# A change to a kernel

A Trainium2 kernel in raw Bass. Each change is traced through the code before it is run; then its result is given, and at the end why.

## The inputs

From the reference program:

~~~python
D_MODEL = 1024
BATCH = 1
SEQ = 256
DEPTH = 2
D_MIX = D_MODEL
CONV_W = D_MIX // 4
CONV_K = 31
POOL_W = D_MIX // 4
POOL_WINDOWS = (2, 4, 8, 16)
POOL_G = 4
POOL_GW = POOL_W // POOL_G
HEAD_DIM = 64
ATTN_W = D_MIX // 2
N_HEADS = ATTN_W // HEAD_DIM
IDX_HEADS = 4
IDX_DIM = 64
TOPK_MAX = 256
Q_BLOCK = 128
ROPE_THETA = 10000.0
PLE_DIM = 256
EPS = 1e-6
SPLITS = (CONV_W, CONV_W, CONV_W,
          POOL_W, POOL_W,
          ATTN_W, ATTN_W, ATTN_W, ATTN_W,
          IDX_HEADS * IDX_DIM, IDX_DIM, IDX_HEADS)
D_IN = 3 * CONV_W + 2 * POOL_W + 4 * ATTN_W + IDX_HEADS * IDX_DIM + IDX_DIM + IDX_HEADS
CTX_LEN = 256
GRID_W = 64
NEG_INF = -1e30
GLA_HEADS = 6
GLA_DK = 32
GLA_DV = 64
GLA_LOWRANK = 16
GLA_TAU = 16.0
GLA_CHUNK = 16
ROPE_BASE = 10000.0
SC_WIDTH = 256
SC_GROUPS = 4
NA_HEADS = 6
NA_DH = 64
NA_WIN_ROWS = 8
NA_WIN_COLS = 16
FFN_DIM = 2816
GLA_QK = GLA_HEADS * GLA_DK
GLA_V = GLA_HEADS * GLA_DV
NA_W = NA_HEADS * NA_DH
_drawn_inputs = setup_inputs
def setup_inputs(seed=0):
    out = dict(first_inputs(seed))
    for name, value in second_inputs(seed + 1).items():
        if name != "x":
            out[name + "_2"] = value
    return out
def setup_inputs(seed=0):
    import zlib
    import numpy as np
    out = dict(_drawn_inputs(seed))
    spreads = {}
    factors = {'conv_dw_b': 4.73,
     'conv_ln_b': 8.0,
     'conv_pw_b': 5.814,
     'pool_b': 6.271,
     'gla_wg2_fw_2': 2.916,
     'gla_bg_fw_2': 8.0,
     'gla_wg2_bw_2': 2.872,
     'gla_bg_bw_2': 8.0,
     'gla_norm_g_2': 6.386,
     'sc_conv_b_2': 8.0,
     'na_rpb_2': 64.0,
     'ffn_conv_b_2': 7.119,
     'norm_ffn_g_2': 2.962}
    for name, (base, spread) in spreads.items():
        noise = np.random.default_rng([zlib.crc32(name.encode()), seed]).standard_normal(out[name].shape)
        drawn = base * np.exp(spread * noise) if base else spread * noise
        out[name] = __import__('jax').numpy.asarray(drawn.astype(out[name].dtype))
    for name, factor in factors.items():
        out[name] = (out[name] * factor).astype(out[name].dtype)
    return out
~~~

## The kernel

This version passes the check below. Parts that the changes do not touch are left out, as marked.

~~~python
from contextlib import ExitStack
import numpy as np
import concourse.bass as bass
from concourse import mybir
F32 = mybir.dt.float32
F32R = mybir.dt.float32r
ALU = mybir.AluOpType
ACT = mybir.ActivationFunctionType
AX_X = mybir.AxisListType.X
P = 128
T = 256
TC = 512
TT = T // P
D = 1024
KS = D // P
DEPTH = 2
UNIT = 1024
EPS = 1e-6
CONV_W, CONV_K, POOL_W = 256, 31, 256
POOL_WINDOWS = (2, 4, 8, 16)
HD, NH1 = 64, 8
IDXH = 4
# ... lines 23 to 26 left out
Z1 = {n: TILES1.index(n) for n in TILES1}
# ... lines 28 to 33 left out
NAH = 6
FFN = 2816
FT = FFN // P
# ... lines 37 to 41 left out
Z2 = {n: TILES2.index(n) for n in TILES2}
NZ2 = len(TILES2)
LAT_ONLY = ("nq", "r", "scb", "scc", "scx")
VW = 384
def param_columns():
    cols, at = {}, 0
    def add(name, n):
# ... lines 49 to 64 left out
ROW_U = 4
ROW_TILES = 12
def unit_widths():
    w, plain = [], []
    def add(widths):
        w.extend(widths)
        plain.extend([False] * len(widths))
    def rows(n):
        w.extend([UNIT] * (n * ROW_U))
        plain.extend([True] * (n * ROW_U))
    for _ in range(DEPTH):
# ... lines 76 to 105 left out
def build(nc, ws, prm, cc, c1, c2, xt, ptin, mat1, bv1, wgp, nab, out):
    with ExitStack() as ctx:
        sems = {}
        def S(name):
            if name not in sems:
                sems[name] = ctx.enter_context(nc.semaphore(name))
            return sems[name]
        def sb(stack, name, shape, dt=F32):
            return stack.enter_context(nc.sbuf_tensor(name, shape, dt))
        X = sb(ctx, "X", [P, KS, TC])
# ... lines 116 to 126 left out
        def cst(name):
            a, n = CC[name]
            return CST[:, a:a + n]
# ... lines 130 to 132 left out
        st = ExitStack()
        K1 = sb(st, "K1", [P, NC1])
        Z = sb(st, "Z", [P, NZ1, T])
        V1 = sb(st, "V1", [P, TT, 512])
# ... lines 137 to 141 left out
        WI = sb(st, "WI", [P, TT, IDXH])
        RL = sb(st, "RL", [P, 2, T])
# ... lines 144 to 153 stand in the diff
        CT = sb(st, "CT", [P, 2, T])
# ... lines 155 to 161 left out
        MS1 = sb(st, "MS1", [P, 4, T])
        st.close()
        mix = ExitStack()
# ... lines 165 to 170 stand in the diff
        GTA = sb(st, "GTA", [P, 4, VW])
        KQ = sb(st, "KQ", [P, 2, TC])
        BM = sb(st, "BM", [P, 2, 6])
        BC = sb(st, "BC", [P, 2, TC])
# ... lines 175 to 191 stand in the diff
        st = ExitStack()
        SQ2 = sb(st, "SQ2", [P, KS, TC])
        TB2 = sb(st, "TB2", [P, KS, TC])
        MS2 = sb(st, "MS2", [P, 4, TC])
        st.close()
        st = ExitStack()
# ... lines 198 to 202 left out
        bank = [ctx.enter_context(nc.psum_tensor(f"bank{i}", [P, 512], F32)) for i in range(8)]
# ... lines 204 to 209 left out
        def bc(ap, n):
            return ap.unsqueeze(1).broadcast_to([ap.shape[0], n, ap.shape[1]])
        def bl(ap, n):
            return ap.unsqueeze(2).broadcast_to([ap.shape[0], ap.shape[1], n])
        def half(h):
            return slice(64 * (h % 2), 64 * (h % 2) + 64)
# ... lines 216 to 225 left out
        class Side:
            def __init__(self, eng, name):
                self.eng, self.name, self.seen, self.u, self.tile = eng, name, {}, 0, 0
            def nth(self, name, k=1):
                self.seen[name] = self.seen.get(name, 0) + k
                return self.seen[name]
# ... lines 232 to 243 stand in the diff
        def _(sp):
# ... lines 245 to 252 left out
            sp.wait_ge(S("x_new"), KS * (DEPTH + 2))
# ... lines 254 to 256 left out
        def _(pool):
# ... lines 258 to 265 left out
            for l in range(DEPTH):
# ... lines 267 to 271 left out
                if l == 0:
                    pool.dma_start(X[:, :, T:TC], xt[:, :, T:TC]).then_inc(S("ld_ctx"), 16)
                pool.wait_ge(S("z_freed"), me.nth("z_freed", 18))
                nc.gpsimd.tensor_copy(PP[:, :, 16:], Z[:, Z1["pin"]:Z1["pin"] + 2, :]).then_inc(S("pool_chain"), 1)
                pool.wait_ge(S("pool_chain"), me.nth("pool_chain"))
                for j in range(4):
                    s = PP[:] if j == 0 else PS[:, j - 1, :, :]
                    nc.gpsimd.tensor_tensor(PS[:, j, :, 16:], s[:, :, 16:], s[:, :, 16 - (1 << j):16 + T - (1 << j)],
                                            ALU.add).then_inc(S("pool_chain"), 1)
# ... lines 281 to 288 left out
                nc.gpsimd.tensor_tensor(PD[:], PD[:], PP[:, :, 16:], ALU.subtract).then_inc(S("pool_ready"), 1)
# ... lines 290 to 296 stand in the diff
                pool.dma_start(K2[:], c2).then_inc(S("ld_c2"), 16)
                pool.dma_start(WG[:], wgp[l]).then_inc(S("ld_c2"), 16)
                pool.wait_ge(S("g_ready"), me.nth("g_ready", 4))
                for i in range(2 * GH):
# ... lines 301 to 303 left out
                    g = GT[:, :, d * 192 + h * GDK:d * 192 + (h + 1) * GDK]
# ... lines 305 to 316 stand in the diff
        def _(pe):
            me = Side(pe, "pe")
            held, made = {}, {}
            def read_by(b, freed):
                made[freed] = made.get(freed, 0) + 1
                held[b] = (S(freed), made[freed])
# ... lines 323 to 328 left out
            def rows(b, s0=0, s1=KS):
                if s0 == 0 and b in held:
                    pe.wait_ge(*held[b])
                for s in range(s0, s1):
                    u = me.u
                    if s % 2 == 0:
                        pe.wait_ge(S(f"raw{u % RAW}"), 16 * (u // RAW + 1))
                    ins = nc.tensor.matmul(bank[b][0:2, :], CV2[:, s, :], RAWB[:, u % RAW, (s % 2) * 512:(s % 2 + 1) * 512],
                                           start=(s == 0), stop=(s == KS - 1))
                    if s % 2 == 1:
                        ins.then_inc(S("unit_done"), 1)
                        me.u += 1
            def columns(b):
                pe.wait_ge(S("rows_copied"), me.nth("rows_copied"))
                for j in range(4):
                    ins = nc.tensor.matmul(bank[b][:, 2 * j:2 * j + 2], ROWS[:, j * P:(j + 1) * P], cst("ident")[0:2, 0:2],
                                           start=True, stop=True)
                ins.then_inc(S("cols_ready"), 1)
                read_by(b, "mod_done")
# ... lines 348 to 390 left out
            def stats(n, sq, p0=0, p1=KS // 2):
                if p0 == 0 and 4 in held:
                    pe.wait_ge(*held[4])
                for p in range(p0, p1):
# ... lines 395 to 399 left out
                    else:
                        ins.then_inc(S("ms_ready"), 1)
                        read_by(4, "ms_eps")
            def stats_behind(m, n, sq):
                if m in (5, 7):
# ... lines 405 to 444 stand in the diff
                rows(5)
                if l == 0:
                    stats(T, Y1)
                rows(6)
                columns(5)
# ... lines 450 to 459 left out
                def index(i):
                    qt, h, b = i // IDXH, i % IDXH, 6 + i % 2
                    nk = P * (qt + 1)
# ... lines 463 to 468 left out
                for t in range(NZ1):
# ... lines 470 to 475 left out
                    if t == 16:
# ... lines 477 to 479 left out
                        for qt in range(TT):
                            if 6 + qt in held:
                                pe.wait_ge(*held[6 + qt])
# ... lines 483 to 489 left out
                        index(2 * (t - 17) + 1)
# ... lines 491 to 505 stand in the diff
                    if 5 in held:
                        pe.wait_ge(*held[5])
                    for k in range(2):
                        ins = nc.tensor.matmul(bank[5][:, 0:T], cst("ones256"), src[:, k, :], start=(k == 0), stop=(k == 1))
# ... lines 510 to 524 stand in the diff
                        pe.wait_ge(*held[2 + m])
# ... lines 526 to 528 left out
                    read_by(2 + m, "pw_freed")
# ... lines 530 to 568 left out
            for l in range(DEPTH):
# ... lines 570 to 653 left out
                for h in range(GH):
# ... lines 655 to 705 left out
                    if uc:
                        for t in range(2):
                            ins = nc.tensor.matmul(bank[b][r, T:TC], V2[:, 2 + t, vh], AF[:, 1, t, :],
                                                   start=(t == 0), stop=(t == 1))
                    ins.then_inc(S("gpv_done"), 1)
                    if h % 2 == 1:
                        read_by(b, "og_read")
# ... lines 713 to 732 stand in the diff
                    stats_behind(m, n, SQ2)
                if uc:
                    rows(5)
                    rows(6)
# ... lines 737 to 745 left out
        def _(act):
            me = Side(act, "act")
            split = 0
            def A(out, in_, func=ACT.Copy, **kw):
                return nc.scalar.activation(out, in_, func, **kw)
# ... lines 751 to 780 left out
            def copy_rows(b, u):
                act.wait_ge(S("unit_done"), u)
                if made_rows[0] > 0:
                    act.wait_ge(S("cols_ready"), me.nth("cols_ready"))
                made_rows[0] += 1
                A(ROWS[:], bank[b][0:2, :]).then_inc(S("rows_copied"), 1)
# ... lines 787 to 809 left out
            def split_hi(n, src, o, given, slabs=range(KS)):
# ... lines 811 to 833 stand in the diff
            act.dma_start(PRM[:], prm).then_inc(S("ld_prm"), 16)
# ... lines 835 to 838 left out
            for l in range(DEPTH):
# ... lines 840 to 849 left out
                for t in range(NZ1):
                    unit()
                    A(Z[:, t, :], bank[me.next_tile()][:, 0:T], ACT.Identity, bias=prm_col(f"bin{l}", t)).then_inc(S("z_freed"), 1)
                    if t == 4:
                        act.wait_ge(S("z_freed"), me.nth("z_freed", 5))
                        A(SG[:], Z[:, Z1["glu"]:Z1["glu"] + 2, :], ACT.Sigmoid).then_inc(S("glu_ready"), 1)
                    if t == 16:
                        for qt in range(TT):
                            act.wait_ge(S("wi_ready"), me.nth("wi_ready"))
                            A(WI[:, qt, :], bank[6 + qt][:, 0:IDXH]).then_inc(S("wi_freed"), 1)
                    if 17 <= t < 21:
                        for i in (2 * (t - 17), 2 * (t - 17) + 1):
                            nk = P * (i // IDXH + 1)
# ... lines 863 to 865 left out
                            A(RL[:, i % 2, 0:nk], bank[6 + i % 2][:, 0:nk], ACT.Relu, scale=HD ** -0.5).then_inc(S("idx_freed"), 1)
                    if t == 22:
                        act.wait_ge(S("rl_used"), me.nth("rl_used", 2))
                    if t == 24:
                        act.wait_ge(S("z_freed"), me.nth("z_freed", 20))
                        A(GT1[:, 0:2, :], Z[:, Z1["cgate"]:Z1["cgate"] + 2, :], ACT.Silu)
                        A(GT1[:, 2:4, :], Z[:, Z1["pgate"]:Z1["pgate"] + 2, :], ACT.Silu)
                        A(GT1[:, 4:6, :], Z[:, Z1["agate"]:Z1["agate"] + 2, :], ACT.Silu)
                act.wait_ge(S("z_freed"), me.nth("z_freed", NZ1 - 25))
# ... lines 875 to 888 stand in the diff
                    A(Y1[:, 2 + m, :], bank[2 + m][:, 0:T], ACT.Identity, bias=PB[:, m:m + 1],
                      scale=prm_col(f"pools{l}", m)).then_inc(S("pw_freed"), 1)
# ... lines 891 to 897 left out
                for m in range(2):
                    act.wait_ge(S("pw_ready"), me.nth("pw_ready"))
                    A(Y1[:, m, :], bank[m][:, 0:T], ACT.Identity, bias=prm_col(f"pwb{l}", m)).then_inc(S("pw_freed"), 1)
# ... lines 901 to 934 left out
            for l in range(DEPTH):
# ... lines 936 to 1033 left out
                        output_hi(h // 2 - 2)
                act.wait_ge(S("gpv_done"), me.nth("gpv_done"))
# ... lines 1036 to 1057 stand in the diff
                guess(MS2[:, 0, 0:n], MS2[:, 2, 0:n], "ms_eps")
                if uc:
                    plain(2 * ROW_U)
# ... lines 1061 to 1067 left out
                for p in range(FT + 2):
                    if p < FT:
                        for w in range(2):
# ... lines 1071 to 1074 left out
                            A(CF[:, w, p % 3, 0:n], bank[me.next_tile()][:, 0:n], ACT.Identity,
                              bias=prm_col(f"fb{l}", j), scale=prm_col(f"fw{l}", 2 * FT + j)).then_inc(S("centre_ready"), 1)
# ... lines 1077 to 1086 left out
        def _(dve):
# ... lines 1088 to 1112 left out
            def rsqrt(m, g, t, out):
                dve.wait_ge(S("rs_guess"), me.nth("rs_guess"))
                for o in (g, out):
                    V.scalar_tensor_tensor(t, m, -0.5, g, ALU.mult, ALU.mult).then_inc(S("dve_chain"), 1)
                    dve.wait_ge(S("dve_chain"), me.nth("dve_chain"))
                    V.tensor_tensor(t, t, g, ALU.mult).then_inc(S("dve_chain"), 1)
                    dve.wait_ge(S("dve_chain"), me.nth("dve_chain"))
                    V.scalar_tensor_tensor(o, t, 1.5, g, ALU.add, ALU.mult).then_inc(S("dve_chain"), 1)
                    dve.wait_ge(S("dve_chain"), me.nth("dve_chain"))
            def stats(n, ms):
                dve.wait_ge(S("ms_ready"), me.nth("ms_ready"))
                V.tensor_scalar(ms[:, 0, 0:n], bank[4][:, 0:n], EPS, None, ALU.add).then_inc(S("ms_eps"), 1)
                rsqrt(ms[:, 0, 0:n], ms[:, 2, 0:n], ms[:, 1, 0:n], ms[:, 3, 0:n])
            def split_lo(n, src, o, done, slabs=range(KS)):
                for s in slabs:
                    dve.wait_ge(S("xh_ready"), me.nth("xh_ready"))
                    V.tensor_tensor(NLO[:, s, o:o + n], src[:, s, 0:n], NHI[:, s, o:o + n].bitcast(F32), ALU.subtract).then_inc(S(done), 1)
            def modulation(b):
                l, first = taken[0] // ROW_TILES, 4 * (taken[0] % ROW_TILES)
                taken[0] += 1
                dve.wait_ge(S("cols_ready"), me.nth("cols_ready"))
# ... lines 1134 to 1163 stand in the diff
            dve.wait_ge(S("dve_chain"), me.nth("dve_chain"))
            dve.wait_ge(S("ld_c1"), 16)
            for l in range(DEPTH):
# ... lines 1167 to 1176 left out
                for t in range(TT):
                    V.tensor_tensor(V1[:, t, :], bank[t][:], BV[:], ALU.add).then_inc(S("v_freed"), 1)
# ... lines 1179 to 1191 left out
                def index(i):
                    qt, h = i // IDXH, i % IDXH
                    nk = P * (qt + 1)
# ... lines 1195 to 1202 left out
                def topk(qt, r0, r1):
                    nk = P * (qt + 1)
                    sc, causal = SC[:, qt, 0:nk], c1v("causal")[:, qt * T:qt * T + nk]
                    if r0 == 0:
                        V.tensor_tensor(sc, sc, causal, ALU.add).then_inc(S("dve_chain"), 1)
# ... lines 1208 to 1214 left out
                        V.tensor_scalar(MB[:, qt, 0:nk], sc, -2.0e38, -1.0e30, ALU.is_gt, ALU.mult).then_inc(S("dve_chain"), 1)
                        dve.wait_ge(S("dve_chain"), me.nth("dve_chain"))
                        V.tensor_tensor(MB[:, qt, 0:nk], MB[:, qt, 0:nk], causal, ALU.add).then_inc(S("dve_chain"), 1)
# ... lines 1218 to 1232 left out
                for t in range(NZ1):
# ... lines 1234 to 1248 left out
                    if t == 17:
                        dve.wait_ge(S("wi_freed"), me.nth("wi_freed", TT))
# ... lines 1251 to 1266 left out
                plain(3 * ROW_U)
# ... lines 1268 to 1283 stand in the diff
                dve.wait_ge(S("o_freed"), me.nth("o_freed", 4))
                dve.wait_ge(S("pw_freed"), me.nth("pw_freed", 2))
                for m in range(2, KS):
                    V.tensor_tensor(Y1[:, m, :], Y1[:, m, :] if m < 4 else OB[:, m - 4, :], GT1[:, m, :], ALU.mult).then_inc(S("y_ready"), 1)
# ... lines 1288 to 1295 left out
                V.tensor_tensor(PLEH[:, 1, :, :], PIN[:], PLEH[:, 0, :, :].bitcast(F32), ALU.subtract).then_inc(S("ple_split"), 1)
                for m in range(KS):
                    unit()
                    V.tensor_tensor(X[:, m, 0:T], X[:, m, 0:T], bank[me.next_tile()][:, 0:T], ALU.add).then_inc(S("wo_freed"), 1)
# ... lines 1300 to 1310 left out
                    V.tensor_tensor(Y1[:, m, :], Y1[:, m, :], SG[:, m % 2, :], ALU.mult).then_inc(S("dve_chain"), 1)
# ... lines 1312 to 1352 left out
            for l in range(DEPTH):
# ... lines 1354 to 1377 left out
                    V.tensor_tensor(a, a, x, ALU.mult).then_inc(S("dve_chain"), 1)
                    dve.wait_ge(S("dve_chain"), me.nth("dve_chain"))
                    w = [prm_col(f"scw{l}", 2 * tap + k) for tap in range(3)]
                    V.tensor_scalar(x, a, w[1], prm_col(f"scbias{l}", k), ALU.mult, ALU.add).then_inc(S("dve_chain"), 1)
                    dve.wait_ge(S("dve_chain"), me.nth("dve_chain"))
                    a, y = seq(a, n), seq(x, n)
                    V.scalar_tensor_tensor(y[:, :, 1:], a[:, :, :-1], w[0], y[:, :, 1:], ALU.mult, ALU.add).then_inc(S("dve_chain"), 1)
                    dve.wait_ge(S("dve_chain"), me.nth("dve_chain"))
                    V.scalar_tensor_tensor(y[:, :, :-1], a[:, :, 1:], w[2], y[:, :, :-1], ALU.mult, ALU.add).then_inc(S("dve_chain"), 1)
# ... lines 1387 to 1466 left out
                for h in range(GH):
# ... lines 1468 to 1483 left out
                    for q in range(2 if uc else 1):
                        dve.wait_ge(S("a_ready"), me.nth("a_ready"))
                        V.tensor_tensor(AM[:], bank[4 + q][:], c2v("mask"), ALU.mult).then_inc(S("am_read"), 1)
                        dve.wait_ge(S("am_read"), me.nth("am_read"))
                        o = AF[:, q, :, :].rearrange("p a (b t) -> p (a b) t", t=P)[:, 0:4:3, :]
                        V.tensor_tensor(o, AM[:, 0:T].rearrange("p (a t) -> p a t", t=P),
                                        AM[:, T:].rearrange("p (a t) -> p a t", t=P), ALU.add).then_inc(S("af_ready"), 1)
# ... lines 1491 to 1501 left out
                dve.wait_ge(S("gpv_done"), me.nth("gpv_done"))
# ... lines 1503 to 1533 stand in the diff
                                    ALU.subtract).then_inc(S("y_split"), 1)
# ... lines 1535 to 1543 left out
                for p in range(FT + 2):
                    if uc and p == 2:
                        modulation(6)
                    if p < FT:
                        for w in range(2):
# ... lines 1549 to 1553 left out
                            V.scalar_tensor_tensor(y[:, :, 1:], b[:, :, :-1], prm_col(f"fw{l}", j),
                                                   y[:, :, 1:], ALU.mult, ALU.add).then_inc(S("dve_chain"), 1)
# ... lines 1556 to 1597 left out
def columns2():
    o = np.cumsum([0, 192, 192, 384, 16, 16, 384, 256, 256, 256, 384, 384, 384])
    q, k, v, lf, lb, r, sb_, sc_, sx, nq, nk, nv = o[:12]
# ... lines 1601 to 1670 left out
def kernel(**inp):
# ... lines 1672 to 1687 left out
    def rows(n):
        nonlocal taken
        for _ in range(n):
            l, c = taken // ROW_TILES, taken % ROW_TILES * 512
            put(tm_units(a["w_ada_2"][l][:, c:c + 512]))
            taken += 1
# ... lines 1694 to 1751 left out
    nab = np.where(inside, a["na_rpb_2"][:, :, dr, dc], f(-1.0e30)).astype(f)
    nab = np.ascontiguousarray(nab.reshape(DEPTH, NAH, TT, P, T).transpose(0, 1, 3, 2, 4))
# ... lines 1754 to 1767 left out
~~~

## The check

Each version is built for the chip and then run in the instruction-level simulator with its race detector on. The run must end, and the outputs must be finite and agree with the reference within bounds. A version can fail by a data race, a semaphore race, a deadlock, NaN or inf, wrong values, a read of memory that it has not written, or a refusal by the build. The simulator fills memory that was never written with NaN and refuses most reads of bytes that still belong to an earlier tile.

## Change 1, to the kernel above

~~~diff
--- before.py
+++ after.py
@@ -144,10 +144,9 @@
         SC = sb(st, "SC", [P, TT, T])
         MB = sb(st, "MB", [P, TT, T])
         M8 = sb(st, "M8", [P, 8])
-        L1 = sb(st, "L1", [P, 3, T])
-        P1 = sb(st, "P1", [P, 3, T])
-        PT1 = sb(st, "PT1", [P, 2, T])
-        ST1 = sb(st, "ST1", [P, 3, 4])
+        L1 = sb(st, "L1", [P, 3, 2, T])
+        PT1 = sb(st, "PT1", [P, 2, 2, T])
+        ST1 = sb(st, "ST1", [P, 3, 4, 2])
         OB = sb(st, "OB", [P, 4, T])
         UP = sb(st, "UP", [P, 2, CONV_K - 1 + T])
         CV = sb(st, "CV", [P, 2, T])
@@ -165,6 +164,8 @@
         K2 = sb(mix, "K2", [P, NC2])
         ZB = sb(mix, "ZB", [P, NZ2, TC])
         V2 = sb(mix, "V2", [P, 4, 2 * VW])
+        AM = sb(mix, "AM", [P, TC])
+        OM = sb(mix, "OM", [P, 3, TC])
         st = ExitStack()
         WG = sb(st, "WG", [64, 192])
         GT = sb(st, "GT", [P, 4, VW])
@@ -175,17 +176,14 @@
         EX = sb(st, "EX", [P, 1280])
         EY = sb(st, "EY", [P, 2, 1280])
         E0 = sb(st, "E0", [64, TC])
-        AM = sb(st, "AM", [P, TC])
         AF = sb(st, "AF", [P, 2, 2, T])
         A0 = sb(st, "A0", [P, 2, T])
-        OM = sb(st, "OM", [P, 3, TC])
         st.close()
         st = ExitStack()
-        NB = sb(st, "NB", [P, 2, TT, TC])
-        L2 = sb(st, "L2", [P, 3, TC])
-        P2 = sb(st, "P2", [P, 3, TC])
-        PT2 = sb(st, "PT2", [P, 2, TC])
-        ST2 = sb(st, "ST2", [P, 3, 4])
+        NB = sb(st, "NB", [P, 2, 2, TT, TC])
+        L2 = sb(st, "L2", [P, 3, 2, TC])
+        PT2 = sb(st, "PT2", [P, 2, 2, TC])
+        ST2 = sb(st, "ST2", [P, 3, 4, 2])
         OY = sb(st, "OY", [P, 3, TC])
         st.close()
         mix.close()
@@ -232,12 +230,12 @@
             def next_tile(self):
                 self.tile += 1
                 return (self.tile - 1) % 4
-        ITEMS1 = [(h, qt, P * (qt + 1), False) for h in range(NH1) for qt in range(TT)]
+        ITEMS1 = [(pr, qt, P * (qt + 1), False) for pr in range(NH1 // 2) for qt in range(TT)]
         def items2(uc):
-            return [(h, qt, T if own else TC, own) for h in range(NAH) for own in ((False, True) if uc else (False,))
+            return [(pr, qt, T if own else TC, own) for pr in range(NAH // 2) for own in ((False, True) if uc else (False,))
                     for qt in range(TT)]
         def ends_pair(it, uc=False):
-            return it[0] % 2 == 1 and it[1] == TT - 1 and it[3] == uc
+            return it[1] == TT - 1 and it[3] == uc
         SH1, SC1, G1, SH2, SC2, G2 = (KS * i for i in range(6))
         block = ctx.enter_context(nc.Block())
         @block.sync
@@ -290,7 +288,7 @@
                 pool.wait_ge(S("pool_ready"), me.nth("pool_ready"))
                 pool.wait_ge(S("z_freed"), me.nth("z_freed", NZ1 - 18))
             pool.wait_ge(S("x_split"), me.nth("x_split", KS * DEPTH))
-            pool.wait_ge(S("s_freed"), me.nth("s_freed", len(ITEMS1) * DEPTH))
+            pool.wait_ge(S("s_freed"), me.nth("s_freed", 2 * len(ITEMS1) * DEPTH))
             pool.wait_ge(S("y_split"), me.nth("y_split", KS * DEPTH))
             for l in range(DEPTH):
                 pool.wait_ge(S("x_split"), me.nth("x_split", KS))
@@ -305,12 +303,14 @@
                     nc.gpsimd.tensor_copy(gates4(i), g.unsqueeze(2).broadcast_to([P, 4, NCH, GDK])).then_inc(S("g4_ready"), 1)
                 pool.wait_ge(S("b_ready"), me.nth("b_ready", 3))
                 pool.wait_ge(S("gpv_done"), me.nth("gpv_done", GH))
-                per_head = TT * (2 if l < DEPTH - 1 else 1)
-                for h in range(NAH):
-                    if h >= 2:
-                        pool.wait_ge(S("s_freed"), me.nth("s_freed", per_head))
-                    pool.dma_start(NB[:, h % 2, :, 0:T], nab[l, h]).then_inc(S(f"ld_nb{h % 2}"), 16)
-                pool.wait_ge(S("s_freed"), me.nth("s_freed", 2 * per_head))
+                nc.gpsimd.memset(NB[:, :, :, :, T:], 0.0).then_inc(S("nb_zeroed"), 1)
+                per_pair = 2 * TT * (2 if l < DEPTH - 1 else 1)
+                for pr in range(NAH // 2):
+                    if pr >= 2:
+                        pool.wait_ge(S("s_freed"), me.nth("s_freed", per_pair))
+                    for e in range(2):
+                        pool.dma_start(NB[:, pr % 2, e, :, 0:T], nab[l, 2 * pr + e]).then_inc(S(f"ld_nb{pr % 2}"), 16)
+                pool.wait_ge(S("s_freed"), me.nth("s_freed", 2 * per_pair))
                 pool.wait_ge(S("y_split"), me.nth("y_split", KS))
                 pool.wait_ge(S("x_split"), me.nth("x_split", KS))
         @block.tensor
@@ -405,40 +405,47 @@
                     stats(n, sq, (m - 5) // 2, (m - 3) // 2)
                 if m == 7:
                     stats(n, sq, 2)
-            def attention(items, score, p, out, uc=False, between=None):
+            def attention(items, score, p, pt_bank, out, uc=False, between=None):
                 n = len(items)
                 for i in range(n + 3):
                     if i < n:
-                        if i % 2 in held:
-                            pe.wait_ge(*held[i % 2])
-                        score(items[i], bank[i % 2]).then_inc(S("s_ready"), 1)
-                        read_by(i % 2, "s_freed")
+                        for e in range(2):
+                            b = 2 * (i % 2) + e
+                            if b in held:
+                                pe.wait_ge(*held[b])
+                        for e in range(2):
+                            b = 2 * (i % 2) + e
+                            ins = score(items[i], e, bank[b])
+                            read_by(b, "s_freed")
+                        ins.then_inc(S("s_ready"), 1)
                     if between is not None:
                         between(i)
                     if 2 <= i < n + 2:
                         j = i - 2
-                        b = 2 + j % 2
-                        pe.wait_ge(S("p_ready"), me.nth("p_ready"))
-                        if b in held:
-                            pe.wait_ge(*held[b])
-                        for k in range(items[j][2] // P):
-                            ins = nc.tensor.transpose(bank[b][:, k * P:(k + 1) * P], p[:, j % 3, k * P:(k + 1) * P], cst("ident"))
-                        ins.then_inc(S("pt_ready"), 1)
-                        read_by(b, "pt_freed")
+                        nk = items[j][2]
+                        for e in range(2):
+                            pe.wait_ge(S("p_ready"), me.nth("p_ready"))
+                            b, c0 = pt_bank(e)
+                            if b in held and (e == 0 or c0 == 0):
+                                pe.wait_ge(*held[b])
+                            for k in range(nk // P):
+                                ins = nc.tensor.transpose(bank[b][:, c0 + k * P:c0 + (k + 1) * P], p[:, j % 3, e, k * P:(k + 1) * P], cst("ident"))
+                            if c0 == 0 and pt_bank(1)[1] > 0:
+                                continue
+                            ins.then_inc(S("pt_ready"), 1)
+                            read_by(b, "pt_freed")
                     if i >= 3:
                         j = i - 3
-                        h, qt, nk, own = it = items[j]
-                        b = 6 + (h // 2) % 2
-                        pe.wait_ge(S("pt_freed"), me.nth("pt_freed"))
-                        if h % 2 == 0 and qt == 0 and not own:
+                        it = items[j]
+                        b = 6 + it[0] % 2
+                        pe.wait_ge(S("pt_freed"), me.nth("pt_freed", 1 if pt_bank(1)[1] > 0 else 2))
+                        if it[1] == 0 and not it[3]:
                             if b in held:
                                 pe.wait_ge(*held[b])
                         ins = out(j, it, bank[b])
+                        ins.then_inc(S("pv_done"), 1)
                         if ends_pair(it, uc):
-                            ins.then_inc(S("pv_done"), 1)
                             read_by(b, "o_freed")
-                        else:
-                            ins.then_inc(S("pv_done"), 1)
             pe.wait_ge(S("ld_cst"), 16)
             pe.wait_ge(S("c_ready"), me.nth("c_ready"))
             for l in range(DEPTH):
@@ -491,15 +498,17 @@
                 pe.wait_ge(S("ld_p1"), 16 * (3 * l + 3))
                 pe.wait_ge(S("z_freed"), me.nth("z_freed", NZ1 - 16))
                 pe.wait_ge(S("rope_done"), me.nth("rope_done"))
-                def score1(it, bk):
-                    h, qt, nk, _ = it
-                    return nc.tensor.matmul(bk[:, 0:nk], Z[half(h), Z1["q"] + h // 2, qt * P:(qt + 1) * P],
-                                            Z[half(h), Z1["k"] + h // 2, 0:nk], start=True, stop=True)
+                def score1(it, e, bk):
+                    pr, qt, nk, _ = it
+                    return nc.tensor.matmul(bk[:, 0:nk], Z[half(e), Z1["q"] + pr, qt * P:(qt + 1) * P],
+                                            Z[half(e), Z1["k"] + pr, 0:nk], start=True, stop=True)
                 def pv1(j, it, bk):
-                    h, qt, nk, _ = it
+                    pr, qt, nk, _ = it
                     for kt in range(nk // P):
-                        ins = nc.tensor.matmul(bk[half(h), qt * P:(qt + 1) * P], V1[:, kt, h * HD:(h + 1) * HD],
-                                               PT1[:, j % 2, kt * P:(kt + 1) * P], start=(kt == 0), stop=(kt == nk // P - 1))
+                        for e in range(2):
+                            h = 2 * pr + e
+                            ins = nc.tensor.matmul(bk[half(e), qt * P:(qt + 1) * P], V1[:, kt, h * HD:(h + 1) * HD],
+                                                   PT1[:, j % 2, e, kt * P:(kt + 1) * P], start=(kt == 0), stop=(kt == nk // P - 1))
                     return ins
                 def channel_mean(src, given, freed):
                     pe.wait_ge(S(given), me.nth(given))
@@ -510,15 +519,16 @@
                     ins.then_inc(S("cstat_ready"), 1)
                     read_by(5, freed)
                 def beside(i):
-                    if i < 2 * KS:
-                        rows(5 - i // KS, i % KS, i % KS + 1)
+                    if i < 4:
+                        rows(5, 2 * i, 2 * i + 2)
+                    if i == 6:
+                        columns(5)
+                    if i == 8:
+                        channel_mean(CV, "conv_ready", "xc_ready")
                     if i == 10:
-                        columns(5)
-                    if i == 12:
-                        channel_mean(CV, "conv_ready", "xc_ready")
-                    if i == 15:
                         channel_mean(CT, "conv_sq", "cvar_eps")
-                attention(ITEMS1, score1, P1, pv1, between=beside)
+                attention(ITEMS1, score1, L1, lambda e: (4, e * T), pv1, between=beside)
+                rows(4)
                 pe.wait_ge(S("pool_ready"), me.nth("pool_ready"))
                 for m in range(2):
                     if 2 + m in held:
@@ -713,20 +723,22 @@
                     elif h > 0:
                         output_mean()
                 output_mean()
-                def score2(it, bk):
-                    h, qt, nk, own = it
+                def score2(it, e, bk):
+                    pr, qt, nk, own = it
                     o = T if own else 0
-                    return nc.tensor.matmul(bk[:, 0:nk], ZB[half(h), Z2["nq"] + h // 2, o + qt * P:o + (qt + 1) * P],
-                                            ZB[half(h), Z2["nk"] + h // 2, o:TC], start=True, stop=True)
+                    return nc.tensor.matmul(bk[:, 0:nk], ZB[half(e), Z2["nq"] + pr, o + qt * P:o + (qt + 1) * P],
+                                            ZB[half(e), Z2["nk"] + pr, o:TC], start=True, stop=True)
                 def pv2(j, it, bk):
-                    h, qt, nk, own = it
+                    pr, qt, nk, own = it
                     o, k0 = (T, 2) if own else (0, 0)
                     for kt in range(nk // P):
-                        ins = nc.tensor.matmul(bk[half(h), o + qt * P:o + (qt + 1) * P],
-                                               V2[:, k0 + kt, VW + h * 64:VW + (h + 1) * 64],
-                                               PT2[:, j % 2, kt * P:(kt + 1) * P], start=(kt == 0), stop=(kt == nk // P - 1))
+                        for e in range(2):
+                            h = 2 * pr + e
+                            ins = nc.tensor.matmul(bk[half(e), o + qt * P:o + (qt + 1) * P],
+                                                   V2[:, k0 + kt, VW + h * 64:VW + (h + 1) * 64],
+                                                   PT2[:, j % 2, e, kt * P:(kt + 1) * P], start=(kt == 0), stop=(kt == nk // P - 1))
                     return ins
-                attention(items2(uc), score2, P2, pv2, uc)
+                attention(items2(uc), score2, L2, lambda e: (4 + e, 0), pv2, uc)
                 pe.wait_ge(S("y_split"), me.nth("y_split", 5))
                 for m in range(KS):
                     fm(KS, n, rhs, "wo_freed", "y_split" if m == 0 else None, 5)
@@ -811,23 +823,30 @@
                 for s in slabs:
                     act.wait_ge(S(given), me.nth(given))
                     A(NHI[:, s, o:o + n], src[:, s, 0:n]).then_inc(S("xh_ready"), 1)
-            def softmax(items, lbuf, pbuf, ptbuf, stb, scale, done, between=None):
+            def softmax(items, lbuf, ptbuf, stb, scale, done, together, between=None):
                 n = len(items)
                 for i in range(n + 2):
                     if i < n:
                         k, nk = i % 3, items[i][2]
                         act.wait_ge(S("l_ready"), me.nth("l_ready"))
-                        A(pbuf[:, k, 0:nk], lbuf[:, k, 0:nk], ACT.Exp, bias=stb[:, k, 1:2], scale=scale,
-                          accum_out=stb[:, k, 2:3]).then_inc(S("e_ready"), 1)
+                        for e in range(2):
+                            A(lbuf[:, k, e, 0:nk], lbuf[:, k, e, 0:nk], ACT.Exp, bias=stb[:, k, 1, e:e + 1], scale=scale,
+                              accum_out=stb[:, k, 2, e:e + 1]).then_inc(S("e_ready"), 1)
                     if between is not None:
                         between(i)
                     if i >= 2:
                         j = i - 2
-                        act.wait_ge(S("pt_ready"), me.nth("pt_ready"))
+                        nk = items[j][2]
                         if j >= 2:
                             act.wait_ge(S("pv_done"), me.nth("pv_done"))
                             done(items[j - 2])
-                        A(ptbuf[:, j % 2, 0:items[j][2]], bank[2 + j % 2][:, 0:items[j][2]]).then_inc(S("pt_freed"), 1)
+                        if together:
+                            act.wait_ge(S("pt_ready"), me.nth("pt_ready"))
+                            A(ptbuf[:, j % 2, :, 0:nk], bank[4][:].rearrange("p (e t) -> p e t", e=2)[:, :, 0:nk]).then_inc(S("pt_freed"), 1)
+                        else:
+                            for e in range(2):
+                                act.wait_ge(S("pt_ready"), me.nth("pt_ready"))
+                                A(ptbuf[:, j % 2, e, 0:nk], bank[4 + e][:, 0:nk]).then_inc(S("pt_freed"), 1)
                 for j in (n - 2, n - 1):
                     act.wait_ge(S("pv_done"), me.nth("pv_done"))
                     done(items[j])
@@ -875,14 +894,14 @@
                 A(GT1[:, 6:8, :], Z[:, Z1["agate"] + 2:Z1["agate"] + 4, :], ACT.Silu).then_inc(S("silu_ready"), 1)
                 def done1(it):
                     if ends_pair(it):
-                        A(OB[:, it[0] // 2, :], bank[6 + (it[0] // 2) % 2][:, 0:T]).then_inc(S("o_freed"), 1)
+                        A(OB[:, it[0], :], bank[6 + it[0] % 2][:, 0:T]).then_inc(S("o_freed"), 1)
                 def beside(i):
+                    if i == 5:
+                        copy_rows(5, me.u + ROW_U)
                     if i == 9:
-                        copy_rows(5, me.u + ROW_U)
-                    if i == 13:
                         act.wait_ge(S("xc_ready"), me.nth("xc_ready"))
                         A(CT[:], CV[:], ACT.Square).then_inc(S("conv_sq"), 1)
-                softmax(ITEMS1, L1, P1, PT1, ST1, HD ** -0.5, done1, beside)
+                softmax(ITEMS1, L1, PT1, ST1, HD ** -0.5, done1, True, beside)
                 guess(MS1[:, 0, :], MS1[:, 2, :], "cvar_eps")
                 for m in range(2):
                     act.wait_ge(S("pw_ready"), me.nth("pw_ready"))
@@ -1036,22 +1055,22 @@
                 A(OM[:, 0, 0:n], bank[6 + (GH // 2 - 1) % 2][:, 0:n], ACT.Square).then_inc(S("osq_ready"), 1)
                 output_hi(GH // 2 - 2)
                 def end_of_gated(i):
-                    if i == 2:
+                    if i == 1:
                         guess(OM[:, 1, 0:n], OM[:, 2, 0:n], "oms_eps")
                         act.wait_ge(S("sc_ready"), me.nth("sc_ready", 2))
                         for k in range(2):
                             A(NHI[:, 3 + k, 0:n], ZB[:, Z2["scx"] + k, 0:n]).then_inc(S("xh_ready"), 1)
-                    if i == 5:
+                    if i == 4:
                         output_hi(GH // 2 - 1)
                 def done2(it):
                     if ends_pair(it, uc):
-                        k = it[0] // 2
+                        k = it[0]
                         A(OY[:, k, 0:n], bank[6 + k % 2][:, 0:n]).then_inc(S("o_freed"), 1)
                         act.wait_ge(S("o_freed"), me.nth("o_freed"))
                         A(NHI[:, 5 + k, 0:n], OY[:, k, 0:n]).then_inc(S("xh_ready"), 1)
                 if l == 0:
                     act.wait_ge(S("o_freed"), me.nth("o_freed", 4 * DEPTH))
-                softmax(items2(uc), L2, P2, PT2, ST2, 1.0, done2, end_of_gated)
+                softmax(items2(uc), L2, PT2, ST2, 1.0, done2, False, end_of_gated)
                 ahead()
                 act.wait_ge(S("y_split"), me.nth("y_split", KS))
                 residual(n, 1, SQ2)
@@ -1134,30 +1153,31 @@
                 V.tensor_tensor(MOD[:, l, first:first + 4, :], bank[b][:, 0:8].rearrange("p (j c) -> p j c", c=2),
                                 bl(prm_col(f"bada{l}", first, 4), 2), ALU.add).then_inc(S("mod_done"), 1)
             taken = [0]
-            def softmax(items, bias, lbuf, pbuf, stb, scale, between=None):
+            def softmax(items, bias, lbuf, stb, scale, together, between=None):
                 n = len(items)
                 for i in range(n + 1):
                     if i < n:
                         k, nk = i % 3, items[i][2]
-                        b = bias(items[i])
+                        if i >= 3:
+                            dve.wait_ge(S("pt_ready"), me.nth("pt_ready", 1 if together else 2))
                         dve.wait_ge(S("s_ready"), me.nth("s_ready"))
-                        if b is None:
-                            V.tensor_copy(lbuf[:, k, 0:nk], bank[i % 2][:, 0:nk])
-                            V.reduce_max(stb[:, k, 0:1], bank[i % 2][:, 0:nk], AX_X).then_inc(S("s_freed"), 1)
-                        else:
-                            V.tensor_tensor_reduce(out=lbuf[:, k, 0:nk], in0=bank[i % 2][:, 0:nk], in1=b, scale=1.0,
-                                                   scalar=-3.0e38, op0=ALU.add, op1=ALU.max,
-                                                   accum_out=stb[:, k, 0:1]).then_inc(S("s_freed"), 1)
-                        dve.wait_ge(S("s_freed"), me.nth("s_freed"))
-                        V.tensor_scalar(stb[:, k, 1:2], stb[:, k, 0:1], -scale, None, ALU.mult).then_inc(S("l_ready"), 1)
+                        for e in range(2):
+                            V.tensor_tensor_reduce(out=lbuf[:, k, e, 0:nk], in0=bank[2 * (i % 2) + e][:, 0:nk], in1=bias(items[i], e),
+                                                   scale=1.0, scalar=-3.0e38, op0=ALU.add, op1=ALU.max,
+                                                   accum_out=stb[:, k, 0, e:e + 1]).then_inc(S("s_freed"), 1)
+                        dve.wait_ge(S("s_freed"), me.nth("s_freed", 2))
+                        V.tensor_scalar(stb[:, k, 1, :], stb[:, k, 0, :], -scale, None, ALU.mult).then_inc(S("l_ready"), 1)
                         if between is not None:
                             between(i)
                     if i >= 1:
                         k, nk = (i - 1) % 3, items[i - 1][2]
-                        dve.wait_ge(S("e_ready"), me.nth("e_ready"))
-                        V.reciprocal(stb[:, k, 3:4], stb[:, k, 2:3]).then_inc(S("dve_chain"), 1)
+                        dve.wait_ge(S("e_ready"), me.nth("e_ready", 2))
+                        V.reciprocal(stb[:, k, 3, :], stb[:, k, 2, :]).then_inc(S("dve_chain"), 1)
                         dve.wait_ge(S("dve_chain"), me.nth("dve_chain"))
-                        V.tensor_scalar(pbuf[:, k, 0:nk], pbuf[:, k, 0:nk], stb[:, k, 3:4], None, ALU.mult).then_inc(S("p_ready"), 1)
+                        for e in range(2):
+                            V.tensor_scalar(lbuf[:, k, e, 0:nk], lbuf[:, k, e, 0:nk], stb[:, k, 3, e:e + 1], None,
+                                            ALU.mult).then_inc(S("p_ready"), 1)
+                me.nth("pt_ready", min(3, n) * (1 if together else 2))
             dve.wait_ge(S("ld_prm"), 16)
             dve.wait_ge(S("ld_x"), 16)
             V.memset(UP[:, :, 0:CONV_K - 1], 0.0).then_inc(S("dve_chain"), 1)
@@ -1268,16 +1288,14 @@
                 def beside(i):
                     if i < 7:
                         taps(min(CONV_K, TAPS_LEFT + 2 * i), min(CONV_K, TAPS_LEFT + 2 * i + 2))
-                    if i == 11:
+                    if i == 7:
                         modulation(5)
-                    if i == 13:
-                        dve.wait_ge(S("cstat_ready"), me.nth("cstat_ready"))
-                        V.tensor_tensor(CV[:], CV[:], bc(bank[5][:, 0:T], 2), ALU.subtract).then_inc(S("xc_ready"), 1)
-                        dve.wait_ge(S("xc_ready"), me.nth("xc_ready"))
-                    if i == 15:
-                        dve.wait_ge(S("cstat_ready"), me.nth("cstat_ready"))
-                        V.tensor_scalar(MS1[:, 0, :], bank[5][:, 0:T], EPS, None, ALU.add).then_inc(S("cvar_eps"), 1)
-                softmax(ITEMS1, lambda it: MB[:, it[1], 0:it[2]], L1, P1, ST1, HD ** -0.5, beside)
+                softmax(ITEMS1, lambda it, e: MB[:, it[1], 0:it[2]], L1, ST1, HD ** -0.5, True, beside)
+                dve.wait_ge(S("cstat_ready"), me.nth("cstat_ready"))
+                V.tensor_tensor(CV[:], CV[:], bc(bank[5][:, 0:T], 2), ALU.subtract).then_inc(S("xc_ready"), 1)
+                dve.wait_ge(S("xc_ready"), me.nth("xc_ready"))
+                dve.wait_ge(S("cstat_ready"), me.nth("cstat_ready"))
+                V.tensor_scalar(MS1[:, 0, :], bank[5][:, 0:T], EPS, None, ALU.add).then_inc(S("cvar_eps"), 1)
                 rsqrt(MS1[:, 0, :], MS1[:, 2, :], MS1[:, 1, :], MS1[:, 3, :])
                 V.tensor_tensor(CV[:], CV[:], bc(MS1[:, 3, :], 2), ALU.mult).then_inc(S("cn_ready"), 1)
                 dve.wait_ge(S("silu_ready"), me.nth("silu_ready"))
@@ -1503,31 +1521,29 @@
                 output(GH // 2 - 1)
                 output_lo(GH // 2 - 2)
                 def end_of_gated(i):
-                    if i == 1:
+                    if i == 0:
                         output_eps()
-                    if i == 3:
+                    if i == 2:
                         for k in range(2):
                             dve.wait_ge(S("xh_ready"), me.nth("xh_ready"))
                             V.tensor_tensor(NLO[:, 3 + k, 0:n], ZB[:, Z2["scx"] + k, 0:n], NHI[:, 3 + k, 0:n].bitcast(F32),
                                             ALU.subtract).then_inc(S("y_split"), 1)
-                    if i == 4:
+                    if i == 3:
                         output_norm(GH // 2 - 1)
-                    if i == 6:
+                    if i == 5:
                         output_lo(GH // 2 - 1)
-                V.memset(NB[:, :, :, T:], 0.0).then_inc(S("dve_chain"), 1)
-                dve.wait_ge(S("dve_chain"), me.nth("dve_chain"))
-                half_loads = [0, 0]
-                def bias2(it):
-                    h, qt, nk, own = it
+                dve.wait_ge(S("nb_zeroed"), l + 1)
+                def bias2(it, e):
+                    pr, qt, nk, own = it
                     if own:
-                        return None
-                    if qt == 0:
-                        half_loads[h % 2] += 1
-                        dve.wait_ge(S(f"ld_nb{h % 2}"), 16 * (NAH // 2 * l + half_loads[h % 2]))
-                    return NB[:, h % 2, qt, :]
+                        return NB[:, pr % 2, e, qt, T:TC]
+                    if qt == 0 and e == 0:
+                        loaded = (2, 1)[pr % 2] * l + pr // 2 + 1
+                        dve.wait_ge(S(f"ld_nb{pr % 2}"), 32 * loaded)
+                    return NB[:, pr % 2, e, qt, :]
                 if l == 0:
-                    me.seen["s_freed"] = len(ITEMS1) * DEPTH
-                softmax(items2(uc), bias2, L2, P2, ST2, 1.0, end_of_gated)
+                    me.seen["s_freed"] = 2 * len(ITEMS1) * DEPTH
+                softmax(items2(uc), bias2, L2, ST2, 1.0, False, end_of_gated)
                 for k in range(3):
                     dve.wait_ge(S("xh_ready"), me.nth("xh_ready"))
                     V.tensor_tensor(NLO[:, 5 + k, 0:n], OY[:, k, 0:n], NHI[:, 5 + k, 0:n].bitcast(F32),
~~~

### Trace

1. Hunks in order.
 - Stage 1 buffers: L1 becomes [P,3,2,T], P1 goes, PT1 doubles, ST1 becomes [P,3,4,2].
 - Mix: AM and OM move out of the gated stack. NB doubles, L2 becomes [P,3,2,TC], P2 goes, PT2 doubles, ST2 changes.
 - Items are head pairs; `ends_pair` drops its parity test.
 - Pool: `s_freed` counts double, it zeroes NB's upper half with `nb_zeroed`, two DMAs per pair.
 - PE `attention`: scores in banks 0-3, transposes in bank 4 (stage 1) or 4 and 5 (stage 2), output in 6 and 7.
 - PE score1, pv1 and `beside`: pair form, rows(5) over four trips, `rows(4)` after attention.
 - PE score2 and pv2: pair form.
 - ACT softmax: in-place Exp, `together` copy. `beside` and `end_of_gated` have new trip numbers; the done functions take it[0] as the pair.
 - DVE softmax: `pt_ready` wait, two reduces, wider reciprocal. Stage 1 mean reads move behind the loop; bias2 is rewritten.

2. Space. Stage 1: L1 is 3·2·256·4 = 6144 bytes, the old L1 plus P1. PT1 adds 2048 and ST1 48. The stage total cannot be formed from printed lines.
 Gated stack: 768+6144+6144+4096+48+4096+5120+10240+2048+4096+2048 = 44848 bytes. With AM and OM (8192) in mix the sum is 53040, as before. Attention stack: 16384+12288+8192+96+6144 = 43104, below 44848. The mix peak does not move.

3. Does the new overlay strike live gated data? NB covers 0..16384 (WG, GT, GTA, most of KQ), L2 reaches 28672, PT2 36864, OY 36960..43104 over E0, AF and A0. The pool memset stands behind `gpv_done` for all GH heads, and the last head's PE product comes after everything that feeds it. DVE also passes the last `gpv_done` before its softmax. The late output steps work on OM, now outside the stack, and AM is outside too. Other operands of `output_norm` are in left-out lines; the printed late steps name no buffer in the overlay.

4. NB. `NB[:, :, :, :, T:]` has four free dims 2,2,2,256, which fits a 4-D pattern, and it is SBUF, legal for GpSimd. The DMAs write 0:T, disjoint bytes. DVE waits `nb_zeroed` ≥ l+1. Own items read `NB[..., T:TC]`, 256 zeros, with nk = T: shapes agree.
 Loads: pair 0 waits ld_nb0 ≥ 32, pair 2 waits 64, pair 1 waits ld_nb1 ≥ 32; in layer 1 the values are 96, 128 and 64. Two DMAs share a semaphore, so can a partial count pass? The wait asks for the full sum of both, and pair 2's loads start only after pair 0's `s_freed`, later than DVE's first wait. per_pair is 8 with context (4 items × 2) and 4 without. Counts match.

5. Score banks. Item 0 uses 0 and 1, item 1 uses 2 and 3, item 2 uses 0 and 1 again behind `held`. DVE frees e=0 then e=1, and `read_by` records them in that order: 1,2,3,4. The two K=64 scores lie in different row tiles. Different row tiles of one tiling mode may not write one bank and quadrant unordered; here each has its own bank.

6. Interleaved pv groups: kt=0 e=0 starts on partitions 0-63, kt=0 e=1 on 64-127 of the same bank, then kt=1 for both. The Trainium skill's PSUM page says a start clears the bank only on the quadrants written, and groups in different quadrants are independent. Neither half's start touches the other's bits. The qt=1 start clears bits over finished qt=0 columns, not their data.

7. Bank 4 in stage 1: e=0 writes columns 0.., e=1 columns 256... The e=0 branch waits held[4] and takes `continue`; e=1 increments `pt_ready` once. ACT reads both halves, one `pt_freed`, and PE waits 1. In stage 2, each e has its own bank and increment, and PE waits 2. These transposes do not accumulate, so clearing bits is harmless. PT slot j%2 is rewritten only after `pv_done` of j-2, attached to the last e=1 matmul; matmuls complete in order.

8. L slot reuse. Item 3 writes slot 0 after `pt_ready` of item 0, which follows both `p_ready` increments and thus ACT's Exp. DVE takes n-3 waits, then `me.nth("pt_ready", min(3, n) ...)` restores the total: stage 1 5+3 = 8, stage 2 with n=12 18+6 = 24. Exp in place is read by DVE after `e_ready` 2. The negated max is written after `s_freed` 2. stb[k,3] feeds the scale behind `dve_chain`. The reduce has one PSUM input.

9. Stage 1 cycle check, n=8. PE trips 0-3 issue rows(5) slabs 0-7. ACT trip 5 copies rows; it needs l_ready of item 5, which needs `pt_ready` of item 2 from PE trip 4. PE trip 6 runs columns(5); DVE trip 7 runs modulation(5). DVE item 7 needs `s_ready` from PE trip 7, after those columns. PE trip 8 runs the CV mean behind `mod_done`. Taps end by DVE trip 6.
 DVE leaves its loop after e_ready of item 7, subtracts the mean and raises `xc_ready`; ACT trip 9 (its last, n+1) squares; PE trip 10 (its last, n+2) takes the second mean. p_ready of item 7, needed at PE trip 9, precedes DVE's mean wait. No cycle.

10. `rows(4)` after attention: held[4] is the last `pt_freed`, from ACT trip 9. The unit order stays rows 5, rows 4. The later copy of bank 4 is left out, and its unit number is not altered by the shift.

11. Stage 2 cycle check. DVE `output_eps` after item 0: whichever of banks 2-5 holds the mean, PE needs it at trip 1 or 2, after item 0's `s_ready`. Banks 0 and 1 are excluded: with `output_eps` at trip 1, the former order would itself have blocked its first two scores. ACT trip 1 makes the guess and NHI 3,4; DVE trip 2 takes them. DVE trip 3 norms, ACT trip 4 does output_hi, DVE trip 5 output_lo.
 In the last layer n=6, DVE trip 5 still exists. The first `done2` with a pair end is item 1, at ACT trip 5, after output_hi, so `xh_ready` order is 3,4, gated, then attention. PE reuses bank 6 for pair 2 at trip 7, with `o_freed` from ACT trip 5.

12. Values: max, Exp, sum and scale are per head through e; V2 and V1 slices use h = 2·pr+e, and nab uses the same index. OB and OY take it[0] as the pair.

13. Nothing found. The riskiest new access is the enlarged NB and OY overlay on gated buffers, closed for the visible users by `pool.wait_ge(S("gpv_done"), ...)` and the move of OM and AM. What remains is the unprinted helper operands and how the simulator treats two open groups in one bank, where the quadrant rule favours the code. The forecast is a pass.

Verdict before the run: it passes the check (chance of passing: 82 in 100).

### Result

The version passed the check. It also gave the right result on a Trainium2 chip.

## Why change 1 passed

A near version failed with a data race:

~~~text
RaceCondition: Single-core race (core 0)
READ(OY) without proper synchronization with prior op WRITE(OY) which is Activation instruction #982, but this READ is only synchronized with Activation instructions through #981.
Prior Instruction I-12787 : ACT Activation wait:S[pv_done]>=30 out=[dt.float32@OY_set:[[1536, 128], [1, 256]]] in=[dt.float32@bank6_set:[[512, 128], [1, 256]], 0, 1, 0] func=ActivationFunctionType.Copy  update:S[o_freed]++1
[cut]
~~~

From that version to this one:

~~~diff
--- before.py
+++ after.py
@@ -1056,10 +1056,10 @@
                 output_hi(GH // 2 - 2)
                 def end_of_gated(i):
-                    if i == 2:
+                    if i == 1:
                         guess(OM[:, 1, 0:n], OM[:, 2, 0:n], "oms_eps")
                         act.wait_ge(S("sc_ready"), me.nth("sc_ready", 2))
                         for k in range(2):
                             A(NHI[:, 3 + k, 0:n], ZB[:, Z2["scx"] + k, 0:n]).then_inc(S("xh_ready"), 1)
-                    if i == 5:
+                    if i == 4:
                         output_hi(GH // 2 - 1)
                 def done2(it):
@@ -1522,14 +1522,14 @@
                 output_lo(GH // 2 - 2)
                 def end_of_gated(i):
-                    if i == 1:
+                    if i == 0:
                         output_eps()
-                    if i == 3:
+                    if i == 2:
                         for k in range(2):
                             dve.wait_ge(S("xh_ready"), me.nth("xh_ready"))
                             V.tensor_tensor(NLO[:, 3 + k, 0:n], ZB[:, Z2["scx"] + k, 0:n], NHI[:, 3 + k, 0:n].bitcast(F32),
                                             ALU.subtract).then_inc(S("y_split"), 1)
-                    if i == 4:
+                    if i == 3:
                         output_norm(GH // 2 - 1)
-                    if i == 6:
+                    if i == 5:
                         output_lo(GH // 2 - 1)
                 dve.wait_ge(S("nb_zeroed"), l + 1)
~~~

The place most easily broken is the last layer of the second attention. There `uc` is false, so `items2(uc)` holds 3 pairs × 2 query tiles = 6 items. The DVE softmax calls `between(i)` only inside `if i < n`, so the callback sees i = 0 to 5.

The passing version has `if i == 5:` before `output_lo(GH // 2 - 1)`, the last trip on which the callback is called. The near version had `if i == 6:`, which runs with 12 items in layer 0 but is skipped with 6.

The ACT loop goes to n + 1, so `output_hi` still ran and raised `xh_ready`, while the DVE never counted it. The later `dve.wait_ge(S("xh_ready"), me.nth("xh_ready"))` was then met by the gated increment, and the first read of `OY[:, k, 0:n]` ran ahead.

The message fits. `pv_done` is 2·8 + 12 = 28 before this layer, so `wait:S[pv_done]>=30` is item 1, the end of pair 0, and 256 columns means no context. At ACT trip 5 of the near version `output_hi` directly precedes that copy, so #981 is likely its last instruction and #982 the OY write. The bodies of `output_hi` and `output_lo` are left out; with the first raising `xh_ready` and the second waiting for it, as `split_hi` and `split_lo` do, the unmatched wait follows from the code. The race comes from the message.

The trace in hindsight. Step 11 decided it: "In the last layer n=6, DVE trip 5 still exists." It also has the `xh_ready` order right: 3, 4, gated, then attention from ACT trip 5. Step 13 ranks the NB and OY overlay as riskiest instead, though step 11 had already closed the tighter place.

The sizes 44848, 53040 and 43104, the load waits 32, 64, 96 and 128, and the `pt_ready` totals 8 and 24 recount correctly.

Steps 3, 10 and 11 leaned on left-out lines: the gated helpers' operands, the bank 4 copy and the bank of the mean. The checker run and the correct chip result leave no failure from these in the tested case.

To carry over. When a loop is shortened and work hangs on fixed trip numbers through a callback, check for the smallest item count that each trip number is still reached on every engine. A skipped callback drops its semaphore count too, so a later wait can be met by an earlier increment.
